# A change to a kernel

A Trainium2 kernel in raw Bass. Each change is traced through the code before it is run; then its result is given, and at the end why.

## The inputs

From the reference program:

~~~python
D_MODEL = 1024
BATCH = 1
SEQ = 256
DEPTH = 1
MLA_HEADS = 8
MLA_Q_RANK = 384
MLA_KV_RANK = 256
MLA_NOPE = 64
MLA_ROPE = 32
MLA_V = 64
ROPE_BASE = 10000.0
DIFF_HEADS = 4
DIFF_D = 64
IN_SPLITS = (MLA_Q_RANK, MLA_KV_RANK, MLA_ROPE,
             2 * DIFF_HEADS * DIFF_D, 2 * DIFF_HEADS * DIFF_D, DIFF_HEADS * 2 * DIFF_D)
IN_WIDTH = sum(IN_SPLITS)
IN_OFFSETS = tuple(int(v) for v in np.cumsum(IN_SPLITS)[:-1])
REL_BUCKETS = 32
REL_MAX_DIST = 128
MEM_LEN = 256
MEM_HEADS = 4
MEM_HEAD_DIM = D_MODEL // MEM_HEADS
D_FF = 2816
Q_BLOCK = 128
ALPHA = (2.0 * DEPTH) ** 0.25
BETA = (8.0 * DEPTH) ** -0.25
LN_EPS = 1e-5
RMS_EPS = 1e-6
DEPTH_2 = 2
HEAD_DIM = 64
N_HEADS = D_MODEL // HEAD_DIM
HEADS_A = (N_HEADS * 3) // 8
HEADS_B = N_HEADS // 4
HEADS_C = N_HEADS - HEADS_A - HEADS_B
D_A = HEADS_A * HEAD_DIM
D_B = HEADS_B * HEAD_DIM
D_C = HEADS_C * HEAD_DIM
D_MIX = D_A + D_B + D_C
D_PROJ = 2 * D_A + 2 * D_B + 3 * D_C
CONV_A_WIDTH = 31
CONV_C_WIDTH = 3
def setup_inputs(seed=0):
    out = dict(first_inputs(seed))
    for name, value in second_inputs(seed + 1).items():
        if name != "x":
            out[name + "_2"] = value
    for name, value in third_inputs(seed + 2).items():
        if name != "x":
            out[name + "_3"] = value
    return out
def setup_inputs(seed=0):
    import zlib
    import numpy as np
    out = dict(_drawn_inputs(seed))
    spreads = {}
    factors = {'q_norm_g': 8.0,
     'kv_norm_g': 8.0,
     'lam_q1': 3.017,
     'lam_k1': 4.56,
     'lam_q2': 2.973,
     'lam_k2': 4.108,
     'diff_norm_g': 3.338,
     'b_gate': 4.084,
     'norm1_g_3': 8.0,
     'q_norm_g_3': 8.0,
     'k_norm_g_3': 8.0,
     'conv_b_3': 8.0,
     'd_skip_3': 200.0,
     'ssd_norm_g_3': 8.0,
     'norm2_g_3': 8.0,
     'w_peer_q_3': 3.755,
     'peer_keys1_3': 3.769,
     'peer_keys2_3': 3.819,
     'peer_u_3': 4.098,
     'peer_v_3': 3.735}
    for name, (base, spread) in spreads.items():
        noise = np.random.default_rng([zlib.crc32(name.encode()), seed]).standard_normal(out[name].shape)
        drawn = base * np.exp(spread * noise) if base else spread * noise
        out[name] = __import__('jax').numpy.asarray(drawn.astype(out[name].dtype))
    for name, factor in factors.items():
        out[name] = (out[name] * factor).astype(out[name].dtype)
    return out
~~~

## The kernel

This version passes the check below. Parts that the changes do not touch are left out, as marked.

~~~python
import math
from contextlib import ExitStack
import numpy as np
import concourse.bass as bass
from concourse import mybir
from concourse.alu_op_type import AluOpType as ALU
F32 = mybir.dt.float32
F32R = mybir.dt.float32r
U32 = mybir.dt.uint32
ACT = mybir.ActivationFunctionType
AX = mybir.AxisListType
P = 128
D = 1024
SEQ = 256
NT = SEQ // P
KD = D // P
# ... lines 17 to 22 left out
HALF = 512
# ... lines 24 to 39 left out
    def __init__(self, kind, slot, tile, cols, ends, split, widths=(), nk=0):
        self.kind, self.slot, self.tile, self.cols, self.split = kind, slot, tile, cols, split
# ... lines 42 to 46 left out
def plan():
    stages = {}
    slot = tile = 0
# ... lines 50 to 52 left out
        slot, tile = slot + len(cols), tile + len(ends)
    def tok(name, nk, widths, split=True):
        s = Stage("tok", 0, 0, [], [], split, nk=nk)
        cols, ends = [], []
        for w in widths:
            kper = s.per_slot(w)
            cols += [min(kper, nk - k) * w for k in range(0, nk, kper)]
            ends.append(len(cols))
        add(name, "tok", cols, ends, split, widths=tuple(widths), nk=nk)
    def rows(name, nk, split=False):
        add(name, "rows", [SLOT] * nk, [nk, nk], split)
    def feat(name, ntile, split=True):
# ... lines 65 to 68 left out
    feat("memk0", 1, False)
    tok("proj", KD, (384, 288, 512))
    feat("qkd", 2)
    tok("qb", Q_RANK // P, (384, 384), False)
    tok("kvb", KV_RANK // P, (512, 512), False)
    tok("gate", KD, (512,) * 4)
# ... lines 75 to 84 stand in the diff
        ffn(f"ffn{2 + 2 * l}")
        feat(f"cina{l}", 2)
        tok(f"bin{l}", KD, (512,))
        feat(f"cinb{l}", 2)
        rows(f"wout{l}", KD)
        ffn(f"ffn{3 + 2 * l}")
    tok("qkv", KD, (512,) * 6)
    tok("gatt", KD, (512, 512))
    tok("z", KD, (512,) * 4)
    tok("atto", KD, (512, 512), False)
    tok("dt", KD, (SSD_H,))
    feat("xbc", 8)
    tok("gssd", KD, (512, 512))
    rows("ssdo", INNER // P, True)
    tok("wo3", KD, (512, 512))
# ... lines 100 to 108 left out
    end = slot
    for i in reversed(range(slot)):
        if not order[i][0]:
            end = i
        run_end[i] = end
    return stages, slot, cols, order, run_end
STAGES, NSLOT, COLS, ORDER, RUN_END = plan()
ROWS = ["ln1", "bgate", "ln2", "ln3", "ln4",
# ... lines 117 to 149 left out
def pack_stream(x):
    out = np.zeros((NSLOT, P, SLOT), np.float32)
    def put_tok(name, w):
        s = STAGES[name]
        slot, c0 = s.slot, 0
        for wd in s.widths:
            kper = s.per_slot(wd)
            blk = w[:, c0:c0 + wd].reshape(s.nk, P, wd)
            for k0 in range(0, s.nk, kper):
                kk = min(kper, s.nk - k0)
                out[slot, :, :kk * wd] = blk[k0:k0 + kk].transpose(1, 0, 2).reshape(P, kk * wd)
                slot += 1
            c0 += wd
# ... lines 163 to 166 left out
    def put_ffn(name, w1, w3, w2):
        s = STAGES[name].slot
        a = w1.reshape(KD, P, NF, P).transpose(2, 1, 0, 3).reshape(NF, P, D)
        b = w3.reshape(KD, P, NF, P).transpose(2, 1, 0, 3).reshape(NF, P, D)
        c = w2.reshape(NF, P, D)
# ... lines 172 to 178 left out
    put_tok("proj", np.concatenate([w[:, :q0], w[:, q0 + 1024:]], axis=1))
    qk = [w[:, q0 + j * 512:q0 + (j + 1) * 512].reshape(D, 8, DIFF_D)[:, QD_ORDER].reshape(D, 512) for j in (0, 1)]
    put_feat("qkd", np.concatenate(qk, axis=1))
    put_tok("gate", x["w_gate"][0])
    put_tok("qb", x["w_q_b"][0])
    put_tok("kvb", x["w_kv_b"][0])
    put_tok("upm", x["w_up_mla"][0])
    put_tok("upd", x["w_up_diff"][0])
# ... lines 187 to 193 stand in the diff
        w = x["w_in_2"][l]
        b0 = 2 * D_A
        c = np.concatenate([w[:, :b0], w[:, b0 + 2 * D_B:]], axis=1)
        put_feat(f"cina{l}", c[:, :D])
        put_feat(f"cinb{l}", c[:, D:])
        put_tok(f"bin{l}", w[:, b0:b0 + 2 * D_B])
        out[STAGES[f"wout{l}"].slot:STAGES[f"wout{l}"].ends[0]] = x["w_out_2"][l].reshape(KD, P, D)[WOUT_K]
    w = x["w_in_3"][0]
    c = 3072
    put_tok("qkv", w[:, :c])
    put_tok("z", w[:, c:c + 2048])
    put_feat("xbc", w[:, c + 2048:c + 6144])
    put_tok("dt", w[:, c + 6144:c + 6176])
    put_tok("gatt", w[:, c + 6176:c + 7200])
    put_tok("gssd", w[:, c + 7200:])
    put_tok("atto", x["w_attn_o_3"][0])
    s = STAGES["ssdo"]
    out[s.slot:s.ends[0]] = x["w_ssd_o_3"][0].reshape(INNER // P, P, D)
    put_tok("wo3", x["w_out_3"][0])
# ... lines 213 to 215 left out
    v = x["peer_v_3"][0].reshape(NKEY, NKEY, D)
# ... lines 217 to 256 left out
def pack_diag(x):
    out = np.zeros((2, P, NDIAG, P), np.float32)
    r = np.arange(P)
    for l in range(2):
        for f in range(3):
            c = slice(f * P, (f + 1) * P)
# ... lines 263 to 267 left out
def shape_constants():
# ... lines 269 to 273 left out
    for t in range(NT):
        dist = (t * P + r)[:, None] - j[None, :]
        c[:, K_MASK + t * SEQ:K_MASK + (t + 1) * SEQ] = np.where(dist >= 0, 0.0, NEG)
        c[:, K_DIST + t * SEQ:K_DIST + (t + 1) * SEQ] = np.where(dist >= 0, dist, -NEG)
# ... lines 278 to 291 left out
def build(nc, wstream, rows, mixrow, cols, diag, consts, relb, keys, x_tok, xT_in, memT_in, ws, out, tbuf):
    ctx = ExitStack()
    with ctx:
# ... lines 295 to 302 left out
        res = sb("res", [P, NT, D])
# ... lines 304 to 312 left out
        psum = ctx.enter_context(nc.psum_tensor("psum", [P, 8, HALF], F32))
# ... lines 314 to 336 left out
        def wait_lin(eng, g):
            if g > 0:
                for t in range(NT):
                    eng.wait_ge(S(f"lin_out{t}"), g)
# ... lines 341 to 345 left out
        def weights(pe, s, turn=0):
            split, o = ORDER[s]
            if split:
                pe.wait_ge(S("w_lo"), o + 1 + LOOP * turn)
                return wpair[:, 0, o % PAIRS], wpair[:, 1, o % PAIRS]
            pe.wait_ge(S(f"loaded{s % RING}"), 16 * (s // RING + 1))
            return (ring[:, s % RING],)
        class Splitter:
# ... lines 354 to 373 left out
            def cover(self, name, n=-1, more=2):
                st = STAGES[name]
                if st.split:
                    end = min(st.ends[n] + more, RUN_END[st.slot])
                    self.to(ORDER[end - 1][1] + 1)
            def begin(self, name, n=3):
                self.to(ORDER[STAGES[name].slot][1] + n)
            def step(self, n=1):
                self.to(self.at + n)
        def products(pe, out_, a, b, start, stop_, signal=None):
            terms = [(0, 0), (0, 1), (1, 0)] if len(a) == 2 else [(0, 0)]
            for n, (i, j) in enumerate(terms):
                last = n == len(terms) - 1
                mm = pe.matmul(out_, a[i], b[j], start=start and n == 0, stop=stop_ and last)
                if last and signal is not None:
                    mm.then_inc(S(signal), 1)
                else:
                    release(mm)
        def part(w, c):
            return [a[:, c] for a in w]
        def bank(g, t):
            return psum[:, 2 * (g % 2) + t, :]
        held = []
        def hold(slot):
            held.append(slot)
# ... lines 399 to 413 left out
        class Count:
            def __init__(self):
                self.at, self.of = 0, {}
            def take(self, name, n):
                self.of[name] = self.at
                self.at += n
                return self.of[name]
        groups = Count()
        QORDER = [("ln1", 4), ("cq", 3), ("q", 4), ("k", 4), ("o", 4), ("mix", 4), ("ln2", 4), ("memo", 4),
# ... lines 423 to 425 left out
        QORDER += [("norm1", 4), ("qk3", 8), ("oa3", 4), ("xs", 8), ("y3", 8), ("mix3", 4), ("norm2", 4),
                   ("peer", 2)]
        for name, n in QORDER:
            groups.take(name, n)
        Q = groups.of
# ... lines 431 to 437 stand in the diff
                if n not in ns:
                    continue
                g = s.tile + n
# ... lines 441 to 446 stand in the diff
                    for k in ks:
                        x_part(pe, k)
                    for t in range(NT):
# ... lines 450 to 460 stand in the diff
            s = STAGES[name]
            kper = s.per_slot(HALF)
            per = s.nk // kper
            n, j = i // per, i % per
            g = s.tile + n
            if j == 0:
                wait_lin(pe, g)
            ws_ = weights(pe, s.slot + i)
            ks = range(j * kper, (j + 1) * kper)
            for t in range(NT):
                for k in ks:
                    end = k == s.nk - 1
                    products(pe, piece_bank(t), src(k, t), part(ws_, slice((k - ks[0]) * HALF, (k - ks[0] + 1) * HALF)),
                             k == 0, end, f"lin_done{t}" if end else None)
# ... lines 475 to 483 stand in the diff
                for t in range(2):
                    for j in range(2):
                        slot = s.slot + 4 * n + 2 * t + j
                        w = weights(pe, slot)
                        for k in range(KD):
                            x_part(pe, k)
                            products(pe, (where or bank)(g, t)[:, j * SEQ:(j + 1) * SEQ],
                                     part(w, slice(k * P, (k + 1) * P)),
                                     [x_[:, k, :] for x_ in src], k == 0, k == KD - 1,
                                     f"lin_done{t}" if j == 1 and k == KD - 1 else None)
                        hold(slot)
                        between(slot + 1 - s.slot)
                    if t == 0 and middle is not None:
                        middle(n)
                if after is not None:
                    after(n)
        def pe_transpose(pe, name, srcs, ready=None, first=0):
            for i, group in enumerate(srcs, first):
# ... lines 502 to 506 left out
                for j, src in enumerate(group):
                    r = src.shape[-1]
                    mm = pe.transpose(psum[0:r, 6 + q % 2, j * P:(j + 1) * P], src, ident)
# ... lines 510 to 512 left out
        def out_transpose(eng, copy, parity, name, n, dst):
            for i in range(n) if isinstance(n, int) else n:
                q = Q[name] + i
                if q % 2 == parity:
                    eng.wait_ge(S("tr_done"), q + 1)
                    to, frm = dst(i, psum[:, 6 + q % 2, :])
                    copy(to, frm).then_inc(S(f"tr_out{parity}"), 1)
        def pairs(src, n=KD):
            return [[src[:, t, c * P:(c + 1) * P] for c in range(c0, min(c0 + 2, n)) for t in range(NT)]
                    for c0 in range(0, n, 2)]
        def into(dst, n=KD):
            def f(i, b):
                m = min(2, n - 2 * i)
                return dst[:, 2 * i:2 * i + m, :], b[:, 0:m * SEQ].rearrange("p (c s) -> p c s", c=m)
# ... lines 527 to 533 left out
        X_ORDER = ["ffn0", "ln1", "o", "mix", "ln2", "memo", "ln3", "n1_0", "mix_0", "n2_0", "n1_1", "mix_1", "n2_1", "norm1",
                   "mix3", "norm2"]
        def quarter(i):
            return slice(4 * (i % 2), 4 * (i % 2) + 4), tt(i // 2)
# ... lines 538 to 726 left out
        def dve_halves(dve, h, src, count):
            dve.tensor_copy(hpair[:, 0, h % 2, :], src).then_inc(S("hid_hi"), 1)
# ... lines 729 to 765 left out
        def dve_peer(dve, split):
# ... lines 767 to 779 left out
            def early_tile(k, i, wi):
# ... lines 781 to 783 left out
                if k < NA:
                    src = ga[:, bass.ds(k + 4 * i, 1), :].rearrange("p o s -> p (o s)")
                else:
                    src = whole(h)
                    g = gb[:, bass.ds(k - NA + 4 * i, 1), :].rearrange("p o s -> p (o s)")
                    dve.tensor_tensor(src, g, weight(k + 4 * i), ALU.mult).then_inc(S("hid_whole"), 1)
# ... lines 790 to 839 left out
        class Rows:
            def __init__(self, dve, chain, stage, scale):
                self.dve, self.chain, self.s, self.scale = dve, chain, STAGES[stage], scale
            def add(self, t, h):
                r = res[:, t, halves(h)]
                self.dve.wait_ge(S(f"lin_done{t}"), self.s.tile + h + 1)
# ... lines 846 to 915 left out
        def act_sqrt(act, name):
            i = NORMS.index(name)
            act.activation(spare, eps_col, ACT.Sqrt)
            for t in range(NT):
                one = slice(t, t + 1)
                if name in LAYER:
                    act.wait_ge(S("norm_ms"), 2 * LAYER.index(name) + t + 1)
                    act.activation(sd[:, one], ms[:, one], ACT.Sqrt).then_inc(S("norm_sd"), 1)
                    continue
                for h in range(2):
# ... lines 926 to 929 left out
                    act.activation(hn[:, t, halves(h)], res[:, t, halves(h)], ACT.Square,
                                   accum_out=ssq[:, t, h:h + 1]).then_inc(S("norm_sq"), 1)
                    act.wait_ge(S("norm_sq"), 4 * RMS.index(name) + 2 * t + h + 1)
                    if h == 0:
                        act.activation(part_ms[:, one], ssq[:, t, 0:1], ACT.Identity, bias=eps_col,
                                       scale=1.0 / D).then_inc(S("norm_part"), 1)
                    else:
                        act.wait_ge(S("norm_part"), 2 * RMS.index(name) + t + 1)
                        act.activation(sd[:, one], ssq[:, t, 1:2], ACT.Sqrt, bias=part_ms[:, one],
                                       scale=1.0 / D).then_inc(S("norm_sd"), 1)
        def pe_norm(pe, name, src):
            for i in range(4):
                pe.wait_ge(S("normed"), 4 * NORMS.index(name) + i + 1)
                q = Q[name] + i
                if i < 2 and q >= 2:
                    pe.wait_ge(S(f"tr_out{q % 2}"), q // 2)
                f, t = quarter(i)
                for j in range(4):
                    c = f.start + j
                    mm = pe.transpose(psum[:, quarter_bank(name, i), j * P:(j + 1) * P],
                                      src[:, i // 2, c * P:(c + 1) * P], ident)
                    if j == 0:
                        release(mm)
                mm.then_inc(S("tr_done"), 1)
        def conv(eng, chain, pad, acc, tiles, upto, taps, w0, b0=None):
            for k in range(upto):
                for f in tiles:
                    w = pcol[:, w0 + f * taps + k:w0 + f * taps + k + 1]
                    src = pad[:, f, k:k + SEQ]
                    if k == 0 and b0 is not None:
                        chain.mark(eng.tensor_scalar(acc[:, f, :], src, w, pcol[:, b0 + f:b0 + f + 1], ALU.mult, ALU.add))
                    elif k == 0:
                        chain.mark(eng.tensor_scalar(acc[:, f, :], src, w, None, ALU.mult))
                    else:
                        chain.wait(len(tiles) - 1)
                        chain.mark(eng.scalar_tensor_tensor(out=acc[:, f, :], in0=src, scalar=w, in1=acc[:, f, :],
# ... lines 966 to 973 left out
                return (i % 2 + 1) if self.causal else NT
        LB, PB, PTB = 18432, 19456, 20480
        def lbuf(i):
            return region(LB, 2, 2, SEQ)[:, i % 2]
        def pbuf(i):
# ... lines 979 to 987 stand in the diff
                        if a.bias is None:
                            pe.wait_ge(S("att_max"), u + i - 1)
                    for e in range(2):
                        h = a.heads(i // 2)[e]
                        w = a.nk(i) * P
                        qk = list(zip(a.qs(h, i % 2), a.ks(h)))
                        for m, (q, k) in enumerate(qk):
                            mm = pe.matmul(psum[:, 4 + i % 2, e * SEQ:e * SEQ + w], q, k[:, 0:w],
                                           start=(m == 0), stop=(m == len(qk) - 1))
                            if e == 0 and m == 0:
                                release(mm)
                    mm.then_inc(S("att_scores"), 1)
                    piece(i)
                j = i - 1
                if 0 <= j < n:
                    pe.wait_ge(S("att_exp"), u + j + 1)
                    if u + j >= 2:
                        pe.wait_ge(S("att_pt"), u + j - 1)
                    for e in range(2):
                        for k in range(a.nk(j)):
                            mm = pe.transpose(psum[:, 6 + j % 2, e * SEQ + k * P:e * SEQ + (k + 1) * P],
                                              pbuf(j)[:, e, k * P:(k + 1) * P], ident)
                    mm.then_inc(S("att_t"), 1)
                j = i - 2
                if 0 <= j < n:
                    pe.wait_ge(S("att_pt"), u + j + 1)
                    if u + j >= 2:
                        pe.wait_ge(S("att_out"), u + j - 1)
                    for e in range(2):
                        h = a.heads(j // 2)[e]
                        for k in range(a.nk(j)):
                            mm = pe.matmul(psum[:, j % 2, e * a.dv:(e + 1) * a.dv],
                                           ptbuf(j)[:, e, k * P:(k + 1) * P], a.vs(h, k),
                                           start=(k == 0), stop=(k == a.nk(j) - 1))
                    mm.then_inc(S("att_pv"), 1)
        def act_attn(act, a, amid=lambda i: None, behind=lambda i: None):
            n, u = a.units, a.u0
            for i in range(n + 1):
                if i < n:
                    w = a.nk(i) * P
                    act.wait_ge(S("att_max"), u + i + 1)
                    if u + i >= 2:
                        act.wait_ge(S("att_t"), u + i - 1)
                    if u + i >= 4:
                        act.wait_ge(S("att_out"), u + i - 3)
                    for e in range(2):
                        src = lbuf(i)[:, e, 0:w] if a.bias is not None else psum[:, 4 + i % 2, e * SEQ:e * SEQ + w]
                        ins = act.activation(pbuf(i)[:, e, 0:w], src, ACT.Exp, bias=nmax[:, i % 4, e:e + 1],
                                             scale=a.scale or 1.0, accum_out=ssum[:, i % 4, e:e + 1])
                    ins.then_inc(S("att_exp"), 1)
                amid(i)
                j = i - 1
                if j >= 0:
                    w = a.nk(j) * P
                    act.wait_ge(S("att_t"), u + j + 1)
                    if u + j >= 2:
                        act.wait_ge(S("att_pv"), u + j - 1)
                    act.copy(ptbuf(j)[:, :, 0:w],
                             psum[:, 6 + j % 2, :].rearrange("p (e k) -> p e k", e=2)[:, :, 0:w]).then_inc(S("att_pt"), 1)
                behind(i)
        def dve_attn(dve, chain, a, put, amid=lambda i: None, behind=lambda i: None):
            n, u = a.units, a.u0
            for i in range(n + 2):
                if i < n:
# ... lines 1052 to 1056 left out
                    if a.bias is None:
                        chain(dve.tensor_reduce(nmax[:, i % 4, :], sc, AX.X, ALU.max))
                        dve.tensor_scalar(nmax[:, i % 4, :], nmax[:, i % 4, :], -a.scale, None,
                                          ALU.mult).then_inc(S("att_max"), 1)
                    else:
                        a.bias(dve, chain, i, sc, lbuf(i)[:, :, 0:w])
                        dve.tensor_reduce(nmax[:, i % 4, :], lbuf(i)[:, :, 0:w], AX.X, ALU.max,
# ... lines 1064 to 1095 left out
        memT = gb[:, 0:8, :]
        mkT = [gb[:, 8:12, :], region(3072, 4, SEQ)]
        mvv = region(4096, NT, 1024)
        mqT = region(6144, KD, SEQ)
        mo = region(8192, NT, 1024)
# ... lines 1101 to 1201 left out
        MEM = Attn("mem", two, 4, False, lambda h, t: [mqT[:, 2 * h + c, tt(t)] for c in range(2)],
# ... lines 1203 to 1208 left out
        def _(sp):
# ... lines 1210 to 1218 left out
            while s < NSLOT:
                end = s
# ... lines 1221 to 1232 left out
            sp.dma_start(out.rearrange("b (t p) d -> p (b t) d", p=P), res[:, :, :]).then_inc(S("stored"), 16)
            sp.wait_ge(S("stored"), 16)
        @block.gpsimd
        def _(pool):
# ... lines 1237 to 1241 left out
            pool.dma_start(res[:, :, :], x_tok.rearrange("b (t p) d -> p (b t) d", p=P)).then_inc(S("x_res"), 16)
# ... lines 1243 to 1255 left out
            pool.dma_start(memT, memT_in).then_inc(S("c_mem"), 16)
# ... lines 1257 to 1260 left out
            for t in range(NT):
                src = bass.AP(tbuf.tensor, 1 + t * P, [[1, P], [512, 8], [1, SEQ]])
                pool.dma_start(dbias[:, t], src).then_inc(S("c_dbias"), 16)
# ... lines 1264 to 1297 left out
        def _(pe):
            X = [xpair[:, a] for a in (0, 1)]
            def xt(k, t):
                return [x_[:, k, tt(t)] for x_ in X]
            def of(b, c0=0):
                return lambda k, t: [b[:, c0 + k, tt(t)]]
# ... lines 1304 to 1310 left out
            def ln1_between(i):
                if i == 1:
                    pe.wait_ge(S("trow"), 1)
                if i == 2:
                    pe_norm(pe, "ln1", res)
            pe_feat(pe, "memk0", [memT], between=ln1_between, where=memk0_bank)
            x_comes("ln1")
            pe_tok(pe, "proj", xt)
# ... lines 1319 to 1325 left out
            pe_feat(pe, "qkd", X, middle=cq_groups)
            pe_transpose(pe, "cq", cqs[2:3], first=2)
            wait_tr(pe, Q["cq"] + 2)
            pe_tok(pe, "qb", of(ctT))
            wait_tr(pe, Q["cq"] + 3)
            pe_tok(pe, "kvb", of(ctT, 3))
            pe.wait_ge(S("roped"), 1)
            for name, src in (("q", qm), ("k", km)):
                pe_transpose(pe, name, [[src[:, t, h, :] for h in (2 * i, 2 * i + 1) for t in range(NT)]
# ... lines 1335 to 1338 left out
            pe_attn(pe, MLA, lambda i: pe_tok_piece(pe, "gate", xt, i))
            pe_attn(pe, DIFF, lambda i: pe_tok_piece(pe, "gate", xt, 8 + i // 2) if i % 2 == 0 else None)
# ... lines 1341 to 1344 left out
            pe_tok(pe, "gate", xt, (3,))
# ... lines 1346 to 1351 left out
            pe_feat(pe, "memk1", [memT], between=o_between)
            wait_tr(pe, Q["o"] + 4)
            pe_tok(pe, "upm", xt)
            pe_tok(pe, "upd", lambda k, t: xt(4 + k, t))
            def mix_between(i):
                if i == 1:
                    pe.wait_ge(S("mixed"), 1)
                    pe_transpose(pe, "mix", pairs(mix)[0:2])
                if i == 2:
                    pe_transpose(pe, "mix", pairs(mix)[2:4], first=2)
# ... lines 1362 to 1372 stand in the diff
            pe_tok(pe, "memo", xt)
            pe_norm(pe, "ln3", res)
            x_comes("ln3")
            pe_ffn(pe, "ffn1")
            for l in range(2):
                pe_norm(pe, f"n1_{l}", hn)
                x_comes(f"n1_{l}")
                pe_ffn(pe, f"ffn{2 + 2 * l}")
                pe_norm(pe, f"mix_{l}", hn)
                x_comes(f"mix_{l}")
                pe_feat(pe, f"cina{l}", X)
                pe_tok(pe, f"bin{l}", xt)
                pe_feat(pe, f"cinb{l}", X)
# ... lines 1386 to 1415 left out
                def wout(js):
                    ws_ = {j: weights(pe, st_out.slot + j)[0] for j in js}
                    for t in range(NT):
                        for n in range(2):
                            for j in js:
                                mm = pe.matmul(bank(st_out.tile + n, t), catT[:, WOUT_K[j], tt(t)],
                                               ws_[j][:, n * HALF:(n + 1) * HALF], start=(j == 0), stop=(j == KD - 1))
                                if j == KD - 1:
                                    mm.then_inc(S(f"lin_done{t}"), 1)
                                else:
                                    release(mm)
                    for j in js:
                        hold(st_out.slot + j)
# ... lines 1429 to 1444 left out
                pe_norm(pe, f"n2_{l}", hn)
                x_comes(f"n2_{l}")
                pe_ffn(pe, f"ffn{3 + 2 * l}")
            pe_norm(pe, "norm1", hn)
            x_comes("norm1")
            pe_tok(pe, "qkv", xt)
            pe_tok(pe, "gatt", xt)
# ... lines 1452 to 1454 left out
            pe_attn(pe, MOBA, lambda i: pe_tok_piece(pe, "z", xt, i))
# ... lines 1456 to 1459 left out
            pe_tok(pe, "atto", of(oaT))
            pe_tok(pe, "dt", xt)
# ... lines 1462 to 1534 left out
            for k in range(16):
# ... lines 1536 to 1538 left out
                if k >= 14:
                    continue
                w = weights(pe, s.slot + k)
                for nn in range(2):
                    for t in range(NT):
                        products(pe, bank(s.tile + nn, t), [xpair[:, a, k % 8, tt(t)] for a in (0, 1)],
                                 part(w, halves(nn)), k == 0, False)
                hold(s.slot + k)
                if k % 2 == 1 and k < 8:
                    y_group(4 + k // 2)
            w = [weights(pe, s.slot + k) for k in (14, 15)]
            for nn in range(2):
                for t in range(NT):
                    for j in range(2):
                        products(pe, bank(s.tile + nn, t), [xpair[:, a, 6 + j, tt(t)] for a in (0, 1)],
                                 part(w[j], halves(nn)), False, j == 1, f"lin_done{t}" if j == 1 else None)
            for k in (14, 15):
                hold(s.slot + k)
            pe_transpose(pe, "mix3", pairs(mix3), ("mix3", 0, 2))
            x_comes("mix3")
            pe_tok(pe, "wo3", xt)
            pe_norm(pe, "norm2", hn)
# ... lines 1561 to 1577 left out
            pe_feat(pe, "pq", X, scores)
# ... lines 1579 to 1602 left out
        def _(act):
# ... lines 1604 to 1606 left out
            def lin(name, t, put, ns=None):
                s = STAGES[name]
                for n in range(s.ntile) if ns is None else ns:
                    split.cover(name, n)
                    act.wait_ge(S(f"lin_done{t}"), s.tile + n + 1)
                    put(n, bank(s.tile + n, t)).then_inc(S(f"lin_out{t}"), 1)
            def tr(name, n, dst):
                out_transpose(act, copy, 0, name, n, dst)
# ... lines 1615 to 1621 left out
            act.wait_ge(S("rel_done"), 1)
            copy(tsb, psum[0:8, 4, :]).then_inc(S("trow"), 1)
            act_sqrt(act, "ln1")
            act_x(act, "ln1")
            split.begin("proj", 2)
            def keys_out(j):
# ... lines 1628 to 1634 stand in the diff
            split.step()
            act.wait_ge(S("c_ms"), 1)
            act.activation(gst[:, 12:16], gst[:, 8:12], ACT.Sqrt).then_inc(S("c_sd"), 1)
            def qkd_out(n, b):
                return copy(qkdT[:, 4 * n:4 * n + 2, :].rearrange("p c s -> p (c s)"), b)
            def cq_out(i, b):
                return (ctT[:, [0, 2, 3][i]:[2, 3, 5][i], :],
                        b[:, 0:[512, 256, 512][i]].rearrange("p (c s) -> p c s", s=SEQ))
            lin("qkd", 0, qkd_out, (0,))
            split.step(2)
            tr("cq", (0, 1), cq_out)
            lin("qkd", 0, qkd_out, (1,))
# ... lines 1647 to 1649 left out
            lin("qb", 0, lambda n, b: copy(qm[:, 0, 4 * n:4 * n + 4, :].rearrange("p h a -> p (h a)"), b[:, 0:384]))
# ... lines 1651 to 1654 left out
            lin("kvb", 0, kv_out)
            split.begin("gate", 2)
            for name, dst in (("q", qT), ("k", kT)):
                tr(name, 4, lambda i, b, dst=dst: (dst[0:96, 2 * i:2 * i + 2, :],
                                                   b[0:96, :].rearrange("p (c s) -> p c s", s=SEQ)))
            act_attn(act, MLA, behind=lambda i: split.step() if i < 8 else None)
            act_attn(act, DIFF, behind=lambda i: split.step() if i < 8 and i % 2 == 0 else None)
            def gate_sigmoid(n):
                act.wait_ge(S("gate_sum"), n + 1)
                c = slice(n * D, (n + 1) * D)
# ... lines 1665 to 1671 left out
            split.begin("upm", 2)
            keys_out(1)
            gate_sigmoid(1)
            split.cover("upm")
            split.cover("upd")
            act_x(act, "mix")
            split.begin("wo", 2)
            values_out(0)
            split.cover("wo")
            act_sqrt(act, "ln2")
# ... lines 1682 to 1689 stand in the diff
            act_x(act, "ln3")
            act_ffn(act, split, "ffn1")
            act_sqrt(act, "ln4")
            for l in range(2):
                act_sqrt(act, f"n1_{l}")
# ... lines 1695 to 1699 left out
                split.cover(f"cina{l}", 0)
                act.wait_ge(S("lin_done0"), s.tile + 1)
                copy(pf[:, 0:2, :].rearrange("p c s -> p (c s)"), bank(s.tile, 0)).then_inc(S("lin_out0"), 1)
                split.cover(f"cina{l}", more=0)
                act.wait_ge(S("lin_done0"), s.tile + 2)
                copy(pf[:, 4:6, :].rearrange("p c s -> p (c s)"), bank(s.tile + 1, 0)).then_inc(S("lin_out0"), 1)
                act.wait_ge(S("lin_out0"), s.tile + 2)
# ... lines 1707 to 1709 left out
                split.cover(f"bin{l}")
                for t in range(NT):
                    act.wait_ge(S(f"lin_done{t}"), s.tile + 1)
                    act.activation(buv[:, t, :], bank(s.tile, t), ACT.Gelu_apprx_tanh).then_inc(S(f"lin_out{t}"), 1)
                act.wait_ge(S("v_ms"), l + 1)
                act.activation(gst[:, 8:10], gst[:, 8:10], ACT.Sqrt).then_inc(S("v_sd"), 1)
                lin(f"cinb{l}", 0, lambda n, b: copy(pf[:, 8 + 4 * n:10 + 4 * n, :].rearrange("p c s -> p (c s)"), b))
# ... lines 1717 to 1723 left out
                split.begin(f"ffn{3 + 2 * l}", 1)
# ... lines 1725 to 1731 left out
            for n in range(s.ntile):
                split.cover("qkv", n)
                c = slice(n * HALF, (n + 1) * HALF)
                act.wait_ge(S("lin_done0"), s.tile + n + 1)
                copy(qkv[:, 0, c], bank(s.tile + n, 0)).then_inc(S("lin_out0"), 1)
# ... lines 1737 to 1740 left out
            def gates(name, ns=(0, 1)):
                s = STAGES[name]
                for n in ns:
                    split.cover(name, n)
                    for t in range(NT):
                        act.wait_ge(S(f"lin_done{t}"), s.tile + n + 1)
                        if t == 1 and n == 0:
                            act.wait_ge(S("lin_out1"), s.tile)
                        act.activation(g3[:, t, n * HALF:(n + 1) * HALF], bank(s.tile + n, t),
# ... lines 1750 to 1756 left out
            def z_out(i):
                n = i // 4
                if i % 4 == 3:
                    act.wait_ge(S("lin_done0"), sz.tile + n + 1)
                    if n == 0:
                        act.wait_ge(S("lin_out0"), sz.tile)
                    copy(zz(0, n, 14336), piece_bank(0)).then_inc(S("lin_out0"), 1)
# ... lines 1764 to 1766 left out
            act_attn(act, MOBA, z_out, z_split)
            tr("oa3", 4, into(oaT))
            split.begin("dt")
# ... lines 1770 to 1772 left out
            split.cover("dt")
# ... lines 1774 to 1779 left out
            for n in range(s.ntile + 1):
# ... lines 1781 to 1784 left out
                    act.wait_ge(S("lin_done0"), s.tile + n + 1)
# ... lines 1786 to 1793 left out
                if m >= 0:
                    act.wait_ge(S("conv3"), m + 1)
                    dst = cvb[:, m % 2] if m < 4 else (bT if m < 6 else cT)[:, 4 * (m % 2):4 * (m % 2) + 4, :]
                    act.activation(dst, cvb[:, m % 2], ACT.Silu).then_inc(S("silu3"), 1)
# ... lines 1798 to 1833 left out
            split.cover("ssdo", more=1)
            split.begin("wo3")
            act_x(act, "mix3")
            split.cover("wo3", more=1)
# ... lines 1838 to 1840 left out
            for n in range(5):
                if n < 4:
                    split.cover("pq", n)
                    act.wait_ge(S("lin_done0"), s.tile + n + 1)
                    copy(pqT[:, 4 * n:4 * n + 2, :].rearrange("p c s -> p (c s)"), bank(s.tile + n, 0))\
# ... lines 1846 to 1866 left out
            def onehot(n):
# ... lines 1868 to 1870 left out
                tok = n * 4 + 3
                act.activation(ohd, iota, ACT.Abs, bias=selT[:, 1, tok:tok + 1], scale=-1.0).then_inc(S("oh_dist"), 1)
# ... lines 1873 to 1891 left out
        def _(dve):
# ... lines 1893 to 1895 left out
            def lin(name, t, put, ns=None):
                s = STAGES[name]
                for n in range(s.ntile) if ns is None else ns:
                    split.cover(name, n)
                    dve.wait_ge(S(f"lin_done{t}"), s.tile + n + 1)
                    put(n, bank(s.tile + n, t)).then_inc(S(f"lin_out{t}"), 1)
            def tr(name, n, dst):
                out_transpose(dve, copy, 1, name, n, dst)
# ... lines 1904 to 1914 left out
            rows = Rows(dve, chain, "ffn0", 0.5 / ALPHA)
            dve_layer(dve, rows, "ln1", LN_EPS / ALPHA ** 2, True)
            rows.row_used("ln1")
            dve_x(dve, "ln1")
            split.begin("proj", 2)
            def keys_out(j):
# ... lines 1921 to 1927 stand in the diff
            wait_lin(dve, STAGES["proj"].tile + 3)
            for t in range(NT):
                chain.mark(dve.bn_stats(bst[:, t, 0:6], cq[:, t, :]))
                chain.mark(dve.bn_stats(bst[:, t, 6:12], ckv[:, t, 0:256]))
            chain.wait()
# ... lines 1933 to 1957 left out
            lin("qkd", 1, qkd_out, (0,))
            split.step(2)
            tr("cq", (0, 1), cq_out)
            lin("qkd", 1, qkd_out, (1,))
            rt = rtmp.rearrange("p h a -> p (h a)")
            for j in range(2):
                chain(dve.tensor_tensor(rt[:, 0:64], mixp[:, 768 + 128 * j:832 + 128 * j],
                                        mixp[:, 832 + 128 * j:896 + 128 * j], ALU.mult))
                chain(dve.tensor_reduce(lam[:, j:j + 1], rt[:, 0:64], AX.X, ALU.add))
# ... lines 1967 to 1980 left out
            lin("qb", 1, lambda n, b: copy(qm[:, 1, 4 * n:4 * n + 4, :].rearrange("p h a -> p (h a)"), b[:, 0:384]))
# ... lines 1982 to 1989 left out
            lin("kvb", 1, kv_out)
            wait_lin(dve, STAGES["kvb"].tile + 2)
            dve.nop().then_inc(S("roped"), 1)
            split.begin("gate", 2)
            wait_row(dve, "bgate")
            def gate_out(n, b):
                g = STAGES["gate"].tile + n
                c = slice(n * HALF, (n + 1) * HALF)
                for t in range(NT):
                    dve.wait_ge(S(f"lin_done{t}"), g + 1)
# ... lines 2000 to 2003 left out
            for name, dst in (("q", qT), ("k", kT)):
                tr(name, 4, lambda i, b, dst=dst: (dst[0:96, 2 * i:2 * i + 2, :],
# ... lines 2006 to 2014 left out
            dve_attn(dve, chain, MLA, lambda j, o: scaled(
                j, o, om[:, j % 2, 128 * (j // 2):128 * (j // 2) + 128].rearrange("p (e d) -> p e d", e=2), 64),
                lambda i: gate_out(i // 4, piece_bank) if i % 4 == 3 and i < 8 else None,
# ... lines 2018 to 2025 left out
            dve_attn(dve, chain, DIFF, put_diff, lambda i: gate_out(2, piece_bank) if i == 6 else None,
# ... lines 2027 to 2031 left out
            for t in range(NT):
                chain.mark(dve.tensor_reduce(gst[:, 4 * t:4 * t + 4], mix[:, t, 0:512].rearrange("p (h d) -> p h d", h=4),
                                             AX.X, ALU.add))
# ... lines 2035 to 2047 left out
            gate_out(3, lambda t: bank(STAGES["gate"].tile + 3, t))
            dve.nop().then_inc(S("row_used"), 1)
            dve_x(dve, "o")
            split.begin("upm", 2)
            keys_out(1)
            for name in ("upm", "upd"):
                s = STAGES[name]
                dve.wait_ge(S("gate_ready"), 1 + (name == "upd"))
                for n in range(2):
                    split.cover(name, n)
                    for t in range(NT):
                        c = slice(n * HALF, (n + 1) * HALF)
                        dve.wait_ge(S(f"lin_done{t}"), s.tile + n + 1)
                        if name == "upm":
                            dve.tensor_tensor(mix[:, t, c], bank(s.tile + n, t), gate[:, t, c], ALU.mult)\
                               .then_inc(S(f"lin_out{t}"), 1)
                        else:
                            g = gate[:, t, D + n * HALF:D + (n + 1) * HALF]
                            dve.tensor_tensor(g, bank(s.tile + n, t), g, ALU.mult).then_inc(S(f"lin_out{t}"), 1)
# ... lines 2067 to 2070 left out
            split.begin("wo", 2)
            values_out(0)
            split.cover("wo")
            rows = Rows(dve, chain, "wo", 1.0 / ALPHA)
            dve_layer(dve, rows, "ln2", LN_EPS / ALPHA ** 2, False)
            rows.row_used("ln2")
# ... lines 2077 to 2086 stand in the diff
            dve_layer(dve, rows, "ln3", LN_EPS / ALPHA ** 2, False)
            rows.row_used("ln3")
            dve.nop().then_inc(S("ws_free"), 1)
            dve_x(dve, "ln3")
            dve_ffn(dve, split, "ffn1")
            rows = Rows(dve, chain, "ffn1", 0.5 / ALPHA)
# ... lines 2093 to 2117 left out
            for l in range(2):
# ... lines 2119 to 2126 left out
                split.cover(f"cina{l}", 0)
                dve.wait_ge(S("lin_done1"), s.tile + 1)
                copy(pf[:, 2:4, :].rearrange("p c s -> p (c s)"), bank(s.tile, 1)).then_inc(S("lin_out1"), 1)
                split.cover(f"cina{l}", more=0)
                dve.wait_ge(S("lin_out0"), s.tile + 1)
# ... lines 2132 to 2140 left out
                def layer_stats(src, cols, sig):
                    for t in range(NT):
                        chain.mark(dve.bn_stats(bst[:, t, 0:6], src(t)))
# ... lines 2144 to 2149 left out
                def layer_rows(src, out_, g, b, cols, sig):
                    dve.wait_ge(S(sig), l + 1)
                    chain.mark(dve.reciprocal(grs[:, cols], gst[:, cols]))
                    for t in range(NT):
                        chain.mark(dve.scalar_tensor_tensor(out=out_[:, t, :], in0=src(t), scalar=mv[:, t, 0:1],
# ... lines 2155 to 2165 left out
                copy(pf[:, 6:8, :].rearrange("p c s -> p (c s)"), bank(s.tile + 1, 1)).then_inc(S("lin_out1"), 1)
# ... lines 2167 to 2172 left out
                layer_stats(lambda t: buv[:, t, 256:512], slice(8, 10), "v_ms")
                split.step()
                layer_rows(lambda t: buv[:, t, 256:512], vtok, lnab[:, 768:1024], lnab[:, 1024:1280], slice(8, 10), "v_sd")
# ... lines 2176 to 2181 left out
                copy(pf[:, 10:12, :].rearrange("p c s -> p (c s)"), bank(s.tile, 1)).then_inc(S("lin_out1"), 1)
# ... lines 2183 to 2186 left out
                copy(pf[:, 14:16, :].rearrange("p c s -> p (c s)"), bank(s.tile + 1, 1)).then_inc(S("lin_out1"), 1)
# ... lines 2188 to 2251 left out
            for n in range(s.ntile):
                split.cover("qkv", n)
                dve.wait_ge(S("lin_done1"), s.tile + n + 1)
                copy(qkv[:, 1, n * HALF:(n + 1) * HALF], bank(s.tile + n, 1)).then_inc(S("lin_out1"), 1)
# ... lines 2256 to 2294 left out
            def z_out(i):
                n = i // 4
                if i % 4 == 3:
# ... lines 2298 to 2300 left out
                    copy(zz(1, n, 14336), piece_bank(1)).then_inc(S("lin_out1"), 1)
# ... lines 2302 to 2308 left out
            for n in range(2):
                for t in range(NT):
                    c = slice(n * HALF, (n + 1) * HALF)
                    dve.wait_ge(S(f"lin_done{t}"), s.tile + n + 1)
# ... lines 2313 to 2318 left out
            for t in range(NT):
                dve.wait_ge(S(f"lin_done{t}"), s.tile + 1)
# ... lines 2321 to 2357 left out
            for n in range(s.ntile):
# ... lines 2359 to 2368 left out
                for k in range(1, SSD_CONV):
                    for f in range(4):
# ... lines 2371 to 2376 left out
                        src, acc = cbuf[:, n % 2, f, k:k + SEQ], cvb[:, n % 2, f, :]
# ... lines 2378 to 2461 left out
            for n in range(2):
                for t in range(NT):
                    c = slice(n * HALF, (n + 1) * HALF)
                    dve.wait_ge(S(f"lin_done{t}"), s.tile + n + 1)
# ... lines 2466 to 2493 left out
            end = ORDER[s.slot + s.nslot - 1][1] + 1
# ... lines 2495 to 2573 left out
            def onehots(n):
                if n >= 2:
                    dve.wait_ge(S("w_done"), n - 1)
                for j in range(4):
                    tok = slice(n * 4 + j, n * 4 + j + 1)
# ... lines 2579 to 2607 left out
def kernel(**inputs):
# ... lines 2609 to 2629 left out
    tbuf = nc.dram_tensor("tbuf", (P, 8, 512), F32, kind="Internal").ap()
# ... lines 2631 to 2634 left out
~~~

## The check

Each version is built for the chip and then run in the instruction-level simulator with its race detector on. The run must end, and the outputs must be finite and agree with the reference within bounds. A version can fail by a data race, a semaphore race, a deadlock, NaN or inf, wrong values, a read of memory that it has not written, or a refusal by the build. The simulator fills memory that was never written with NaN and refuses most reads of bytes that still belong to an earlier tile.

## Change 1, to the kernel above

~~~diff
--- before.py
+++ after.py
@@ -75,10 +75,12 @@
     feat("memk1", 1, False)
     tok("upm", 4, (512, 512))
     tok("upd", 4, (512, 512))
-    tok("memv0", KD, (512,), False)
+    tok("memv0", KD, (256,), False)
     tok("wo", KD, (512, 512))
-    tok("memv1", KD, (512,), False)
+    tok("memv1", KD, (256,), False)
     feat("memq", 2)
+    tok("memv2", KD, (256,), False)
+    tok("memv3", KD, (256,), False)
     tok("memo", KD, (512, 512))
     ffn("ffn1")
     for l in range(2):
@@ -187,7 +189,8 @@
     put_tok("wo", x["w_o"][0])
     for j in range(2):
         put_feat(f"memk{j}", x["mem_w_kv"][0][:, j * HALF:(j + 1) * HALF])
-        put_tok(f"memv{j}", x["mem_w_kv"][0][:, D + j * HALF:D + (j + 1) * HALF])
+    for j in range(4):
+        put_tok(f"memv{j}", x["mem_w_kv"][0][:, D + j * SEQ:D + (j + 1) * SEQ])
     put_feat("memq", x["mem_w_q"][0])
     put_tok("memo", x["mem_w_o"][0])
     for l in range(2):
@@ -431,7 +434,7 @@
         U0 = {"mla": 0, "diff": 8, "mem": 16, "moba": 20}
         FT0 = {f"ffn{i}": i * NF for i in range(6)}
         FT0["peer"] = 6 * NF
-        def pe_tok(pe, name, src, ns=range(8), between=lambda i: None):
+        def pe_tok(pe, name, src, ns=range(8), between=lambda i: None, where=None):
             s = STAGES[name]
             slot = ([s.slot] + s.ends)[ns[0]]
             for n, w in enumerate(s.widths):
@@ -441,6 +444,7 @@
                 kper = s.per_slot(w)
                 if g >= 2:
                     wait_lin(pe, g - 1)
+                dst = where or (lambda t: bank(g, t)[:, 0:w])
                 for k0 in range(0, s.nk, kper):
                     ks = range(k0, min(k0 + kper, s.nk))
                     ws_ = weights(pe, slot)
@@ -450,11 +454,13 @@
                         for k in ks:
                             rhs = part(ws_, slice((k - k0) * w, (k - k0 + 1) * w))
                             end = k == s.nk - 1
-                            products(pe, bank(g, t)[:, 0:w], src(k, t), rhs, k == 0, end,
+                            products(pe, dst(t), src(k, t), rhs, k == 0, end,
                                      f"lin_done{t}" if end else None)
                     hold(slot)
                     slot += 1
                     between(slot - s.slot)
+        def late_values(j):
+            return lambda t: psum[:, 2 + t, (j - 2) * SEQ:(j - 1) * SEQ]
         def memk0_bank(g, t):
             return psum[:, 5 - t, :]
         def pe_tok_piece(pe, name, src, i):
@@ -475,9 +481,20 @@
             hold(s.slot + i)
         def piece_bank(t):
             return psum[:, 2 + t, :]
-        def pe_feat(pe, name, src, after=None, middle=None, between=lambda i: None, where=None):
+        def pe_feat_slot(pe, name, i, src):
+            s = STAGES[name]
+            w = weights(pe, s.slot + i)
+            t, j = i % 4 // 2, i % 2
+            for k in range(KD):
+                products(pe, piece_bank(t)[:, j * SEQ:(j + 1) * SEQ], part(w, slice(k * P, (k + 1) * P)),
+                         [x_[:, k, :] for x_ in src], k == 0, k == KD - 1,
+                         f"lin_done{t}" if j == 1 and k == KD - 1 else None)
+            hold(s.slot + i)
+        def pe_feat(pe, name, src, after=None, middle=None, between=lambda i: None, where=None, ns=range(8)):
             s = STAGES[name]
             for n in range(s.ntile):
+                if n not in ns:
+                    continue
                 g = s.tile + n
                 if g >= 2 and where is None:
                     wait_lin(pe, g - 1)
@@ -979,9 +996,10 @@
             return region(PB, 2, 2, SEQ)[:, i % 2]
         def ptbuf(i):
             return region(PTB, 2, 2, SEQ)[:, i % 2]
-        def pe_attn(pe, a, piece=lambda i: None):
+        def pe_attn(pe, a, piece=lambda i: None, before=lambda i: None):
             n, u = a.units, a.u0
             for i in range(n + 2):
+                before(i)
                 if i < n:
                     if u + i >= 2:
                         pe.wait_ge(S("att_exp" if a.bias is None else "att_max"), u + i - 1)
@@ -1362,11 +1380,22 @@
             pe_tok(pe, "memv0", of(memT), between=mix_between)
             x_comes("mix")
             pe_tok(pe, "wo", xt)
-            pe_tok(pe, "memv1", of(memT), between=lambda i: pe_norm(pe, "ln2", res) if i == 2 else None)
+            pe_tok(pe, "memv1", of(memT), between=lambda i: pe_norm(pe, "ln2", res) if i == 1 else None)
             x_comes("ln2")
-            pe_feat(pe, "memq", X)
-            wait_lin(pe, STAGES["memo"].tile)
-            pe_attn(pe, MEM)
+            pe_feat(pe, "memq", X, ns=(0,))
+            sq = STAGES["memq"]
+            def mem_before(i):
+                if i in (0, 2):
+                    wait_lin(pe, sq.tile + 1 + i // 2)
+                if i == 4:
+                    wait_lin(pe, STAGES["memo"].tile)
+            def mem_piece(i):
+                if i < 2:
+                    for j in range(2):
+                        pe_feat_slot(pe, "memq", 4 + 2 * i + j, X)
+                else:
+                    pe_tok(pe, f"memv{i}", of(memT), where=late_values(i))
+            pe_attn(pe, MEM, mem_piece, mem_before)
             pe.wait_ge(S("mo_ready"), 1)
             pe_transpose(pe, "memo", pairs(mo))
             x_comes("memo")
@@ -1628,7 +1657,8 @@
                 lin(f"memk{j}", 0, lambda n, b: copy(mkT[j][:, 0:2, :].rearrange("p c s -> p (c s)"),
                                                      b if j else memk0_bank(0, 0)))
             def values_out(j):
-                lin(f"memv{j}", 0, lambda n, b: copy(mvv[:, 0, j * HALF:(j + 1) * HALF], b))
+                lin(f"memv{j}", 0, lambda n, b: copy(mvv[:, 0, j * SEQ:(j + 1) * SEQ],
+                                                     b[:, 0:SEQ] if j < 2 else late_values(j)(0)))
             keys_out(0)
             lin("proj", 0, lambda n, b: copy([cq[:, 0, :], ckv[:, 0, :], vd[:, 0].rearrange("p h d -> p (h d)")][n],
                                              b[:, 0:STAGES["proj"].widths[n]]))
@@ -1682,8 +1712,19 @@
             act_x(act, "ln2")
             split.begin("memq", 2)
             values_out(1)
-            lin("memq", 0, lambda n, b: copy(mqT[:, 4 * n:4 * n + 2, :].rearrange("p c s -> p (c s)"), b))
-            act_attn(act, MEM)
+            def queries_out(n):
+                lin("memq", 0, lambda n, b: copy(mqT[:, 4 * n:4 * n + 2, :].rearrange("p c s -> p (c s)"),
+                                                 b if n == 0 else piece_bank(0)), (n,))
+            def mem_amid(i):
+                if i == 0:
+                    split.cover("memq", 1)
+                if i == 1:
+                    queries_out(1)
+                if i in (2, 3):
+                    values_out(i)
+            queries_out(0)
+            act_attn(act, MEM, mem_amid)
+            split.begin("memo", 2)
             act_x(act, "memo")
             split.cover("memo", more=1)
             act_sqrt(act, "ln3")
@@ -1921,7 +1962,8 @@
                 lin(f"memk{j}", 1, lambda n, b: copy(mkT[j][:, 2:4, :].rearrange("p c s -> p (c s)"),
                                                      b if j else memk0_bank(0, 1)))
             def values_out(j):
-                lin(f"memv{j}", 1, lambda n, b: copy(mvv[:, 1, j * HALF:(j + 1) * HALF], b))
+                lin(f"memv{j}", 1, lambda n, b: copy(mvv[:, 1, j * SEQ:(j + 1) * SEQ],
+                                                     b[:, 0:SEQ] if j < 2 else late_values(j)(1)))
             keys_out(0)
             lin("proj", 1, lambda n, b: copy([cq[:, 1, :], ckv[:, 1, :], vd[:, 1].rearrange("p h d -> p (h d)")][n],
                                              b[:, 0:STAGES["proj"].widths[n]]))
@@ -2077,10 +2119,22 @@
             dve_x(dve, "ln2")
             split.begin("memq", 2)
             values_out(1)
-            lin("memq", 1, lambda n, b: copy(mqT[:, 4 * n + 2:4 * n + 4, :].rearrange("p c s -> p (c s)"), b))
+            def queries_out(n):
+                lin("memq", 1, lambda n, b: copy(mqT[:, 4 * n + 2:4 * n + 4, :].rearrange("p c s -> p (c s)"),
+                                                 b if n == 0 else piece_bank(1)), (n,))
+            def mem_amid(i):
+                if i == 0:
+                    split.cover("memq", 1)
+                if i == 1:
+                    queries_out(1)
+                if i in (2, 3):
+                    values_out(i)
+            queries_out(0)
             dve_attn(dve, chain, MEM, lambda j, o: scaled(
-                j, o, mo[:, j % 2, 512 * (j // 2):512 * (j // 2) + 512].rearrange("p (e d) -> p e d", e=2), 256))
+                j, o, mo[:, j % 2, 512 * (j // 2):512 * (j // 2) + 512].rearrange("p (e d) -> p e d", e=2), 256),
+                mem_amid)
             dve.nop().then_inc(S("mo_ready"), 1)
+            split.begin("memo", 2)
             dve_x(dve, "memo")
             split.cover("memo", more=1)
             rows = Rows(dve, chain, "memo", 1.0 / ALPHA)
~~~

### Trace

1. Hunks in order.
- plan: memv0 and memv1 shrink to width 256; memv2 and memv3 follow memq. Tile and slot numbers shift.
- pack_stream: four `put_tok(f"memv{j}")` of SEQ columns each.
- pe_tok gains `where`; `dst = where or bank(g, t)[:, 0:w]`.
- `late_values(j)`: `psum[:, 2 + t, (j - 2) * SEQ:(j - 1) * SEQ]`, banks 2 and 3.
- `pe_feat_slot` writes `piece_bank(t)` (bank 2+t) and signals lin_done{t}; pe_feat gains `ns`.
- pe_attn gains `before(i)`.
- PE: ln2 norm at `i == 1`; memq tile 0 only; `mem_before`, `mem_piece` inside MEM attention.
- ACT and DVE: `values_out` with SEQ columns, `queries_out`, `mem_amid`, `split.begin("memo", 2)`. Semaphores: lin_done0/1, lin_out0/1, att_*, w_lo.

2. Numbering. Let G = `STAGES["memq"].tile`. memv1 is G-1, memq G and G+1, memv2 G+2, memv3 G+3, memo G+4 and G+5. `SLOT` is 1024 (rows store D columns). `per_slot` is left out. The old memv1 fired the norm at `i == 2`; with width 256 and 8 k-tiles, 2048 columns need at least 2 slots, so `between` sees 1 and 2, and `i == 1` fires once. mix_between also gets 1 and 2, so both transposes run. Packing: D + 4·256 = 2048, in bounds.

3. Slot order on PE. memq slots 0..3 in pe_feat, then piece(0) slots 4,5, piece(1) slots 6,7, piece(2) memv2, piece(3) memv3, then memo. That is plan order. MEM has `units` 4 (U0 mem 16, moba 20), so i runs 0..5 and `piece` fires for 0..3. Slot 4,5: t = 0, j = 0,1, lin_done0 reaches G+2; slot 6,7: t = 1, lin_done1 reaches G+2. The counts match `lin`'s wait `s.tile + n + 1`.

4. Writes of pieces into banks 2 and 3 against the bank parity. `bank(G, t)` is bank 2·(G%2)+t. Counting tiles needs the left-out `ffn` and first stages. If G were odd, memq tile 0 sits in banks 2,3; `mem_before(0)` waits lin_out0/1 >= G+1, so both copies of tile G and of G-1 are done before piece(0) writes. Either parity is covered, and banks 0,1 are free for the PV matmuls at i = 2.

5. piece(1) writes bank 3 while ACT's `queries_out(1)` reads bank 2 after lin_done0 >= G+2: different banks. DVE reads bank 3 after lin_done1 >= G+2. `mem_before(2)` waits `sq.tile + 1 + 1` = G+2: both query copies done before scores of unit 2 (heads of pair 1, mqT chunks 4..7) and before memv2 is written. Units 0,1 use chunks 0..3, covered by G+1. Closed.

6. memv2 in piece(2): g = G+2, `wait_lin(pe, g - 1)` = G+1, already exceeded. Writes banks 2,3 columns 0:256. Each k-group has start at k == 0; one group per bank is open at a time. lin_done{t} reaches G+3.

7. memv3 in piece(3): g = G+3, pe_tok waits only `wait_lin(pe, g - 1)` = lin_out >= G+2. lin_out reaches G+2 with the memq tile 1 copies; the copy of memv2 raises it to G+3. `mem_before(3)` does nothing: `if i in (0, 2)` and `if i == 4`. memv3 writes `psum[:, 2 + t, 256:512]`; ACT's `values_out(2)` reads `psum[:, 2, 0:256]` and DVE's reads `psum[:, 3, 0:256]`. The columns are disjoint, the bank is the same, all 128 partitions. The question: does another wait order these?

8. PE waits before piece(3), with u = 16. In iteration 2 after the piece: `att_exp >= u+2`, `att_pt >= u`, then `att_pt >= u+1`, `att_out >= u-1`. In iteration 3 before the scores: `att_exp` or `att_max >= u+2`, and for no bias also `att_max >= u+2`. ACT's order in iteration 2: exp of unit 2 (att_exp = u+3), then `amid(2)` = `values_out(2)`, then the pt copy (att_pt = u+2). The waits on att_exp u+2 (exp of unit 1, ACT iteration 1) and att_pt u+1 (ACT iteration 1) all lie before `values_out(2)`. DVE: att_max u+2 is unit 1, in DVE iteration 1; att_out u-1 belongs to DIFF. `weights` for memv3 waits on `loaded`, since the stage is unsplit; the ring load depends on earlier slots' places in the ring being freed, not on the memv2 copy. No printed wait puts the memv2 copies before the memv3 matmuls.

9. Is the overlap real in time? ACT starts its read when lin_done0 = G+3 fires on the last memv2 matmul of t = 0. PE then finishes t = 1, does unit-1 transposes, the PV of unit 0, scores of unit 3, and starts memv3 into bank 2. ACT must first finish exp of unit 2, which waits on DVE's att_max for unit 2, so the copy can easily land during memv3. The Trainium skill, page "PSUM — Partial Sum Buffer", states that a TensorE write and a ScalarE or VectorE read on the same bank and quadrant collide even at disjoint columns, raise an error and give wrong reads, and that guarding must be by bank × quadrant, not by address. This is an unordered same-bank pair: a data race.

10. Does the passing code allow such pairs elsewhere? In pe_attn the score banks 4/5 and transpose banks 6/7 alternate by bank with waits two units back; pe_tok's `g - 1` wait relies on banks alternating by `g % 2`. `late_values` drops that alternation while keeping the `g - 1` wait, which is the gap. The start flag of memv3 clears only bits over the bank, not memv2's data, so values alone stay intact.

11. Values for PV. Unit 0 (j = 0 at i = 2) uses heads 0,1: memv0 and memv1, both copied by lin_out >= G+1. Unit 2 (i = 4) uses heads 2,3; `mem_before(4)` waits `STAGES["memo"].tile` = G+4, both late copies. `heads` and `vs` are left out.

12. Deadlock test. PE before(2) needs ACT `amid(1)`, which needs att_max u+2 and lin_done0 G+2, both from PE iterations 0,1; ACT's iteration 0 pt copy needs att_t u+1 from PE iteration 1. PE iteration 1 piece needs split slots 6,7 from `split.cover("memq", 1)` in `amid(0)` on ACT and DVE, which need unit-0 scores and the release of earlier slots. `RUN_END` caps the cover at memq's end since memv2 is unsplit; `split.begin("memo", 2)` resumes after. PE before(4) needs `values_out(3)`: ACT `amid(3)` follows exp of unit 3, which waits att_t u+2 (PE iteration 2) and att_max u+4. DVE's att_max of unit 3 follows DVE iteration 2, whose left-out output part waits PV of unit 0 (PE iteration 2). No cycle appears. The Splitter body and the slot reuse waits are left out.

13. memo tile G+4: pe_tok waits G+3 and before(4) gave G+4; banks 2,3 are free, banks 0,1 are behind `mo_ready`. lin_out increments stay one per tile per t, for the memq and memv tiles ACT on lin_out0 and DVE on lin_out1, in tile order.

14. Weighing. Counts, shapes and orderings close except step 7 to 9: memv3's matmuls into banks 2 and 3 are unordered with the ACT and DVE reads of memv2 in the same banks. The bytes differ, so the finding depends on the check treating a PSUM bank conflict as a race, which it lists. The forecast is a data race.

Verdict before the run: it fails with a data race (chance of passing: 30 in 100).

### Result

The version failed with a data race.

~~~text
PsumBankConflict: PSUM bank conflict (core 0): PE WRITE(psum) and the earlier Activation READ(psum) both use PSUM bank 2, partitions 0-31, and nothing orders them: the earlier instruction is Activation instruction #262 and engine PE is only synchronized with Activation instructions through #259.
Prior Instruction I-14651 : ACT TensorCopy wait:S[lin_done0]>=28 out=[dt.float32@arena_set+4608:[[32768, 128], [1, 256]]] in=[dt.float32@psum_set+1024:[[4096, 128], [1, 256]]]  update:S[lin_out0]++1
Current Instruction I-3353 :  PE Matmult wait:S[loaded1]>=592 out=[dt.float32@psum_set+1280:[[4096, 128], [1, 256]]] in=[dt.float32@ring_set+1024:[[4096, 128], [1, 256]], dt.float32@gb_set:[[3072, 128], [1, 128]]] start_tensor_calc=True stop_tensor_calc=False tile_size=(128, 128) tile_position=(0, 0) 
~~~

## Trying a fix

Steps 7 to 9 found it. `lin_done0` >= 28 makes memv2 tile 27: ACT reads PSUM from 1024 while memv3's Matmult writes from 1280, both in bank 2. With `where`, `pe_tok` must await all earlier tiles' copies, so that shared wait is the place.

~~~diff
--- before.py
+++ after.py
@@ -444,5 +444,5 @@
                 kper = s.per_slot(w)
                 if g >= 2:
-                    wait_lin(pe, g - 1)
+                    wait_lin(pe, g - 1 if where is None else g)
                 dst = where or (lambda t: bank(g, t)[:, 0:w])
                 for k0 in range(0, s.nk, kper):
~~~

memv3 now waits for `lin_out0` and `lin_out1` >= 28, so both memv2 copies precede its writes to banks 2 and 3. Those copies need the memv2 matmuls and attention work PE issues by iteration 2, so no cycle appears. memv2's new wait for 27 repeats `mem_before(2)`. The tile count before memo grows by two, keeping bank parity. Left-out reuse of gb, the ring or the split weights could still hide a second fault; a pass is more likely. Chance of passing: 84 in 100.

The patched version passed the check.

The pass confirms that a PE wait for 28 closes the conflict and deadlocks nothing; it was not run on a chip. The patch cures the fault and keeps the whole change. It gives up the overlap of memv3's matmuls, and of the PE work issued after them, with the memv2 copies. memv2's raised wait repeats `mem_before(2)`. The claim before this run that no cycle appears rested partly on left-out lines of `dve_attn` and the Splitter.

## Why change 1 failed

The deciding rule comes from the Trainium skill, page "PSUM — Partial Sum Buffer": two engines on one bank and quadrant at the same time collide even at disjoint columns.

Before the change `bank(g, t)` alternated by `g % 2` for the memv tiles, so the `g - 1` wait sufficed for them.

On a chip an overlap would raise a collision error and likely corrupt the read (not run).

The trace in hindsight. Step 8 decided the case by showing that no printed wait of PE before memv3 depends on the copies of `values_out(2)`.

Step 12 is false in "ACT's iteration 0 pt copy": at i = 0 `act_attn` has j = -1 and makes no such copy. The copy of unit 0, which waits att_t u+1, comes in ACT iteration 1. The deadlock argument stands, because PE iteration 1 posts att_t u+1 before `mem_before(2)`, and in ACT iteration 1 `amid(1)` comes before that copy.

Step 2 rested on the left-out `per_slot` and `SLOT`, steps 11 and 12 on `heads`, `vs`, the Splitter and dve_attn's output part. The patched version keeps those lines and ran to the end with correct values in the simulator. The result settles step 14's doubt: the check treats a same-bank pair at disjoint columns as a race. The section on the check lists a data race and does not name a bank conflict, so step 14's "which it lists" holds only for the race.

To carry over. When a change redirects matmul outputs so that consecutive tiles share a PSUM bank, recount each inherited wait that assumed alternating banks: where the write and the previous tile's copy touch the same bank and quadrant, some wait must order the write after the copy, even at disjoint columns.
